# A change to a kernel

A Trainium2 kernel in raw Bass. Each change is traced through the code before it is run; then its result is given, and at the end why.

## The inputs

From the reference program:

~~~python
D_MODEL = 1024
BATCH = 1
SEQ = 256
DEPTH = 2
N_MEM = 256
DN_HEADS = 4
DN_DK = 128
DN_DV = 128
DN_CONV = 4
DN_CHUNK = 64
SWA_HEADS = 8
SWA_KV_HEADS = 2
SWA_DH = 64
WINDOW = 128
XA_HEADS = 4
XA_DH = 128
D_FF = 2816
N_BRANCH = 3
BRANCH_W = 512
DEEPNORM_ALPHA = (2 * DEPTH) ** 0.25
DEEPNORM_BETA = (8 * DEPTH) ** -0.25
LN_EPS = 1e-5
RMS_EPS = 1e-6
NEG_INF = -1e30
IN_SPLITS = (DN_HEADS * DN_DK, DN_HEADS * DN_DK, DN_HEADS * DN_DV, DN_HEADS, DN_HEADS,
             DN_HEADS * DN_DV, SWA_HEADS * SWA_DH, SWA_KV_HEADS * SWA_DH, SWA_KV_HEADS * SWA_DH,
             XA_HEADS * XA_DH, N_BRANCH * D_MODEL)
D_IN = sum(IN_SPLITS)
VALUE_SEGMENTS = (2, 8)
GROUP_WIDTH = D_MODEL // 4
N_GROUPS = 5
MIX_WIDTH = N_GROUPS * GROUP_WIDTH
POOL_WINDOWS = (2, 4, 8, 16)
POOL_CH = GROUP_WIDTH // len(POOL_WINDOWS)
CONV_WIDTH = 31
SHORT_CONV_WIDTH = 3
DIFF_HEADS = 4
DIFF_HEAD_DIM = GROUP_WIDTH // (2 * DIFF_HEADS)
MEM_HEADS = 4
Q_BLOCK = 128
PEER_HEADS = 8
def setup_inputs(seed=0):
    out = dict(first_inputs(seed))
    for name, value in second_inputs(seed + 1).items():
        if name != "x":
            out[name + "_2"] = value
    return out
def setup_inputs(seed=0):
    import zlib
    import numpy as np
    out = dict(_drawn_inputs(seed))
    spreads = {}
    factors = {'mem': 4.434,
     'mem_ln_g': 8.0,
     'mem_ln_b': 8.0,
     'dn_a_log': 2.8,
     'dn_norm_w': 8.0,
     'swa_sinks': 8.0,
     'w_mem_kv': 3.291,
     'conv_ln_g_2': 5.393,
     'conv_ln_b_2': 5.619,
     'diff_qk_norm_2': 5.92,
     'diff_subln_2': 6.026,
     'mem_norm_2': 4.252,
     'mem_qk_norm_2': 4.002,
     'group_norm_2': 2.775,
     'norm_ffn_2': 7.8}
    for name, (base, spread) in spreads.items():
        noise = np.random.default_rng([zlib.crc32(name.encode()), seed]).standard_normal(out[name].shape)
        drawn = base * np.exp(spread * noise) if base else spread * noise
        out[name] = __import__('jax').numpy.asarray(drawn.astype(out[name].dtype))
    for name, factor in factors.items():
        out[name] = (out[name] * factor).astype(out[name].dtype)
    return out
~~~

## The kernel

This version passes the check below. Parts that the changes do not touch are left out, as marked.

~~~python
import math
from contextlib import ExitStack
import numpy as np
import concourse.bass as bass
from concourse import mybir
F32 = mybir.dt.float32
U32 = mybir.dt.uint32
ALU = mybir.AluOpType
ACT = mybir.ActivationFunctionType
AX = mybir.AxisListType
P = 128
D = 1024
KC = D // P
T = 256
TT = T // P
DEPTH = 2
# ... lines 17 to 19 left out
CHUNK = 64
SW_HEADS = 8
SW_DH = 64
# ... lines 23 to 26 left out
BLOCKS = 16
SLAB = BLOCKS * P
RING = 3
# ... lines 30 to 38 left out
WIN_AT = MEM_AT + MEM_SLABS
# ... lines 40 to 42 left out
SLABS = FFN2_AT + GU_SLABS + DOWN_SLABS
REVS = SLABS // RING
TAIL = SLABS % RING
SKIP = (RING - TAIL) % RING
# ... lines 47 to 62 left out
    def __init__(self, sem, per_layer, before=0):
        self.sem, self.per_layer, self.before = sem, per_layer, before
    def at(self, layer, n):
        return layer * self.per_layer + (self.before + n)
class Steps:
    def __init__(self, eng, sem):
        self.eng, self.sem, self.n = eng, sem, 0
    def restart(self):
        self.eng.sem_clear(self.sem)
        self.n = 0
    def did(self, instruction):
        instruction.then_inc(self.sem, 1)
        self.n += 1
    def join(self):
        self.eng.wait_ge(self.sem, self.n)
# ... lines 78 to 83 left out
def first_block(nc, x, x_in, stream, wba, params, memT, mem_ln, consts):
    used = []
    with ExitStack() as ctx:
        def sb(name, *shape):
            return ctx.enter_context(nc.sbuf_tensor(name, [P, *shape], F32))
# ... lines 89 to 91 left out
        def sig(name, per_layer, before=0):
            return Signal(sem(name), per_layer, before)
        bank = [ctx.enter_context(nc.psum_tensor(f"bank{i}", [P, 512], F32)) for i in range(8)]
# ... lines 95 to 103 left out
        arena = sb("arena", 24 * T)
# ... lines 105 to 112 left out
        eps = sb("eps", 2)
# ... lines 114 to 149 left out
        def c_(name, n=P):
            return cst[:, CONST_AT[name]:CONST_AT[name] + n]
# ... lines 152 to 154 left out
        slab_done = sig("slab_done", SLABS + SKIP, RING)
# ... lines 156 to 189 left out
        tok_done = sig("tok_done", 4)
        tok_ready = sig("tok_ready", 4)
# ... lines 192 to 256 left out
        def _(pe):
# ... lines 258 to 279 left out
            def ffn(l, f, at):
                whole = GU_SLABS // RING
                with pe.Fori(0, whole) as i:
                    pe.wait_ge(x_ready.sem, x_ready.at(l, 2 * f * KC))
                    for jj in range(RING):
                        slot = slab_loaded[jj]
# ... lines 286 to 313 left out
            with pe.Fori(0, DEPTH) as l:
# ... lines 315 to 337 left out
                def project(w):
                    weights = slab(l, WIN_AT + w)
# ... lines 340 to 560 left out
        def _(act):
# ... lines 562 to 587 left out
            with act.Fori(0, DEPTH) as l:
# ... lines 589 to 650 left out
                for i in range(4):
                    act.wait_ge(l2_done.sem, l2_done.at(l, i + 1))
                    fn(sq[:, 2 * i:2 * i + 2, :].rearrange("p c t -> p (c t)"), bank[3 + i][:, :], ACT.Sqrt,
                       bias=eps[:, 1:2]).then_inc(l2_std.sem, 1)
# ... lines 655 to 659 left out
                for kv in range(2):
                    rows = slice(kv * SW_DH, (kv + 1) * SW_DH)
# ... lines 662 to 685 left out
                for h in range(HEADS):
                    act.wait_ge(xa_max.sem, xa_max.at(l, h + 1))
                    for qt in range(TT):
                        n = 2 * h + qt
                        fn(prob[:, n * T:n * T + T], bank[ATT[h]][:, qt * T:qt * T + T], ACT.Exp,
                           bias=sm[:, 1, n:n + 1], scale=P ** -0.5,
                           accum_out=sm[:, 2, n:n + 1]).then_inc(xa_exp.sem, 1)
# ... lines 693 to 710 left out
                for h in range(SW_HEADS):
                    for qt in range(TT):
                        a, b = (0, P) if qt == 0 else (P, 3 * P)
                        n = SW_HEADS * qt + h
                        part = prob[:, h * 3 * P + a:h * 3 * P + b]
                        fn(part, part, ACT.Exp, bias=sm[:, 1, n:n + 1],
                           accum_out=sm[:, 2, n:n + 1]).then_inc(sw_exp.sem, 1)
                fn(sm[:, 5, :], sm[:, 4, :], ACT.Exp).then_inc(sw_exp.sem, 1)
                for i in range(2):
                    act.wait_ge(o_ms.sem, o_ms.at(l, i + 1))
                    fn(Y[:, i].rearrange("p h c -> p (h c)"), bank[3 + i][:, :], ACT.Sqrt,
                       bias=eps[:, 1:2]).then_inc(o_std.sem, 1)
# ... lines 723 to 739 left out
        def _(dve):
            v = nc.vector
            step = Steps(dve, dve_step)
            def norm_center(l, n):
                dve.wait_ge(ln_mean.sem, ln_mean.at(l, n + 1))
                for half in range(2):
                    part = y[:, 4 * half:4 * half + 4, :]
# ... lines 747 to 755 left out
            def residual(l, n, pair, b):
                part = slice(2 * pair, 2 * pair + 2)
# ... lines 758 to 795 left out
            with dve.Fori(0, DEPTH) as l:
# ... lines 797 to 839 left out
                    last = v.tensor_tensor(bdiag[:, tt], heads("ident"), row(0, tt), ALU.mult)
# ... lines 841 to 843 left out
                for t in range(3 * HEADS):
# ... lines 845 to 848 left out
                    src, acc = pad[:, w % 3, t % 2, :], conv[:, t % 2, :]
# ... lines 850 to 921 left out
                    step.did(v.tensor_tensor(Y[:, tt], heads("ident"), lt[:, tt], ALU.subtract))
                    dve.wait_ge(lq_done.sem, lq_done.at(l, tt + 1))
                    v.tensor_tensor(X[:, tt], heads("ident"), bank[3 + tt][:, :].rearrange("p (h c) -> p h c", h=HEADS),
                                    ALU.subtract).then_inc(xy_ready.sem, 1)
# ... lines 926 to 948 left out
                def new_values(n):
# ... lines 950 to 952 left out
                    rows = slice(half * CHUNK, P)
# ... lines 954 to 1037 left out
                for pair in range(OUT_SLABS):
                    dve.wait_ge(slab_done.sem, slab_done.at(l, OUT_AT + pair + 1))
# ... lines 1040 to 1047 left out
GT = GROUP // P
N_GROUPS = 5
EPS2 = 1e-6
POOL_EDGE = 8
# ... lines 1052 to 1056 left out
PEER_HEADS, KEYS, TOPK = 8, 128, 16
EXPERTS = KEYS * KEYS
S_MEMK, S_MEMV, S_DQ, S_DK, S_UM, S_DV, S_GATE, S_CONV, S_POOL, S_H, S_BG, S_CG = range(12)
MIX_USES = 12
S_OUT = 12
OUT2_BLOCKS = N_GROUPS * GT * KC
S_KEYS = S_OUT + OUT2_BLOCKS // BLOCKS
S_WQ = S_KEYS + 1
# ... lines 1065 to 1072 stand in the diff
POOL_RCOUNT = ALIBI + DF_HEADS * TT * T
IND32 = POOL_RCOUNT + GT * T
# ... lines 1075 to 1086 left out
M_GROUP = _cols(N_GROUPS * GT)
M_LAM, M_1LAM, M_BASE = (_cols(1) for _ in range(3))
# ... lines 1089 to 1095 stand in the diff
        def sem(name):
            return ctx.enter_context(nc.semaphore("b_" + name))
        def sig(name, per_layer, before=0):
            return Signal(sem(name), per_layer, before)
        bank = [ctx.enter_context(nc.psum_tensor(f"pbank{i}", [P, 512], F32)) for i in range(8)]
# ... lines 1101 to 1104 left out
        xn = sb("xn", KC, T)
        memh = sb("memh", KC, T)
        qall = sb("qall", PEER_HEADS, 2, T)
        flat_q = qall[:, :, :, :].rearrange("p h j t -> p (h j t)")
        memg = flat_q[:, 0:8 * T].rearrange("p (c t) -> p c t", t=T)
        qk = flat_q[:, 8 * T:16 * T].rearrange("p (n t) -> p n t", t=GT * T)
        sq = sb("sq2", KC, T)
# ... lines 1112 to 1147 stand in the diff
        masked = sb("masked", TOPK * TOPK)
        top = sb("top", 2, TOPK)
        topi = sb("topi", 2, TOPK, dt=U32)
        cand = sb("cand", TOPK, TOPK)
        best = sb("best", TT, TOPK)
        besti = sb("besti", TOPK, dt=U32)
# ... lines 1154 to 1167 stand in the diff
        prm_loaded = sig("prm_loaded", 16)
        slab_loaded = [sig(f"slab_loaded{k}", 16 * len(range(k, SLABS2, RING2))) for k in range(RING2)]
        slab_done = sig("slab_done", SLABS2 + SKIP2, RING2)
# ... lines 1171 to 1173 left out
        xn_ready = sig("xn_ready", 2 * KC, KC)
# ... lines 1175 to 1217 left out
        cat_ready = sig("cat_ready", N_GROUPS * GT)
        out_done = sig("out_done", 3)
        x_mixed = sig("x_mixed", 4)
# ... lines 1221 to 1239 stand in the diff
        stored = sem("stored")
        zeroed = sem("zeroed")
# ... lines 1242 to 1247 left out
        def _(sp):
            sp.sem_inc(slab_done.sem, RING2)
            sp.dma_start(cst[:, :], consts).then_inc(in_loaded, 16)
            sp.dma_start(memh[:, :, :], mem2T).then_inc(in_loaded, 16)
            whole = SLABS2 // RING2
            with sp.Fori(0, DEPTH) as l:
                with sp.Fori(0, whole) as rev:
                    for k in range(RING2):
                        sp.wait_ge(slab_done.sem, l * slab_done.per_layer + rev * RING2 + (k + 1))
                        sp.dma_start(ring[:, k].rearrange("p b n -> p (b n)"),
                                     stream[l * SLABS2 + rev * RING2 + k]).then_inc(slab_loaded[k].sem, 16)
                for k in range(SLABS2 % RING2):
# ... lines 1260 to 1268 stand in the diff
            tr = nc.tensor.transpose
            def slab(l, s):
# ... lines 1271 to 1284 left out
            def by_token(out_, w, lhs):
                for tt in range(TT):
                    for k in range(KC):
                        last = mm(out_[:, tt * GROUP:tt * GROUP + GROUP], lhs[:, k, tt * P:tt * P + P],
# ... lines 1289 to 1295 stand in the diff
                def project(u):
                    w = slab(l, u)
# ... lines 1298 to 1301 left out
                    last.then_inc(slab_done.sem, 1)
# ... lines 1303 to 1306 left out
                pe.wait_ge(xn_ready.sem, xn_ready.at(l, KC))
# ... lines 1308 to 1400 left out
                for pair in range(KC // 2):
                    if pair == BANKS:
                        pe.wait_ge(x_mixed.sem, x_mixed.at(l, 1))
                    for half in range(2):
                        for k in range(N_GROUPS * GT):
# ... lines 1406 to 1412 left out
                            if n % BLOCKS == 0:
                                last.then_inc(slab_done.sem, 1)
                    if pair < KC // 2 - 1:
# ... lines 1416 to 1471 stand in the diff
            step = Steps(act, act_step)
            def squares(l, n, src, ready=None):
# ... lines 1474 to 1478 left out
            def root(l, n):
                act.wait_ge(rms_done.sem, rms_done.at(l, n + 1))
                fn(std[:, :], stat[:, 0:T], ACT.Sqrt, bias=eps[:, 0:1]).then_inc(rms_std.sem, 1)
# ... lines 1482 to 1485 left out
            with act.Fori(0, DEPTH) as l:
                step.restart()
                act.wait_ge(x_done.sem, x_done.at(l, 0))
                act.dma_start(prm[:, :], params[l]).then_inc(prm_loaded.sem, 16)
# ... lines 1490 to 1492 left out
                act.wait_ge(xn_ready.sem, xn_ready.at(l, 0))
# ... lines 1494 to 1497 left out
                def projected(u):
                    act.wait_ge(slab_done.sem, slab_done.at(l, u + 1))
# ... lines 1500 to 1518 left out
                for i in range(4):
                    act.wait_ge(qk_ms.sem, qk_ms.at(l, i + 1))
                    fn(sq[:, 2 * i:2 * i + 2, :].rearrange("p c t -> p (c t)"), bank[3 + i][:, :], ACT.Sqrt,
                       bias=eps[:, 0:1]).then_inc(qk_std.sem, 1)
# ... lines 1523 to 1530 left out
                for n in range(16):
                    fn(ds[:, n, :], ds[:, n, :], ACT.Exp, bias=sm[:, 1, n:n + 1],
                       accum_out=sm[:, 2, n:n + 1]).then_inc(ds_exp.sem, 1)
# ... lines 1534 to 1544 left out
                for h in range(DF_HEADS):
                    act.wait_ge(dt_done.sem, dt_done.at(l, h + 1))
                    fn(dT[:, 4 * h:4 * h + 4, :].rearrange("p b q -> p (b q)"), bank[3 + h][:, :],
                       ACT.Copy).then_inc(dt_copied.sem, 1)
                act.wait_ge(do_done.sem, do_done.at(l, 1))
                fn(sq[:, 0:2, :].rearrange("p c t -> p (c t)"), bank[1][:, :], ACT.Square).then_inc(do_sq.sem, 1)
                fn(cat[:, 4:6, :].rearrange("p c t -> p (c t)"), bank[1][:, :], ACT.Copy).then_inc(do_copied.sem, 1)
                for h in range(MA_HEADS):
                    act.wait_ge(mt_done.sem, mt_done.at(l, h + 1))
                    fn(mT[:, 4 * h:4 * h + 4, :].rearrange("p b q -> p (b q)"), bank[3 + h][:, :],
                       ACT.Copy).then_inc(mt_copied.sem, 1)
                act.wait_ge(ccentered.sem, ccentered.at(l, 1))
                fn(csq[:, :, :], cv[:, :, :], ACT.Square).then_inc(csq_ready.sem, 1)
                act.wait_ge(cvar_done.sem, cvar_done.at(l, 1))
                fn(std[:, :], stat[:, T:2 * T], ACT.Sqrt, bias=eps[:, 0:1]).then_inc(cstd.sem, 1)
                act.wait_ge(do_ms.sem, do_ms.at(l, 1))
                fn(sq[:, 2:4, :].rearrange("p c t -> p (c t)"), bank[3][:, :], ACT.Sqrt,
                   bias=eps[:, 0:1]).then_inc(do_std.sem, 1)
                act.wait_ge(mo_done.sem, mo_done.at(l, 1))
                fn(cat[:, 8:10, :].rearrange("p c t -> p (c t)"), bank[2][:, :], ACT.Copy).then_inc(cat_act.sem, 1)
                for i in range(GT):
                    act.wait_ge(cscaled.sem, cscaled.at(l, i + 1))
                    fn(cv[:, i, :], cv[:, i, :], ACT.Silu, bias=prm[:, M_CB + i:M_CB + i + 1]).then_inc(csilu.sem, 1)
                act.wait_ge(pw_done.sem, pw_done.at(l, 1))
                fn(cat[:, 2:4, :].rearrange("p c t -> p (c t)"), bank[0][:, :], ACT.Copy).then_inc(cat_act.sem, 1)
                act.wait_ge(cat_act.sem, cat_act.at(l, 3))
                act.wait_ge(cat_dve.sem, cat_dve.at(l, 2))
                fn(arena[:, 0:N_GROUPS * GT * T], cat[:, :, :].rearrange("p c t -> p (c t)"), ACT.Square).then_inc(cat_sq.sem, 1)
                for k in range(3):
                    act.wait_ge(cat_ms.sem, cat_ms.at(l, k + 1))
                    n = min(2, N_GROUPS - 2 * k) * T
                    at = (N_GROUPS * GT + 2 * k) * T
                    fn(arena[:, at:at + n], bank[4 + k][:, 0:n], ACT.Sqrt, bias=eps[:, 0:1]).then_inc(cat_std.sem, 1)
                squares(l, 1, x, x_mixed)
                root(l, 1)
# ... lines 1580 to 1624 stand in the diff
            step = Steps(dve, dve_step)
            stt = v.scalar_tensor_tensor
# ... lines 1627 to 1630 left out
            def normed(l, n, gains):
                over_root(l, n)
                for c in range(KC):
# ... lines 1634 to 1640 stand in the diff
                v.memset(zero[:], 0.0)
            v.memset(eps[:, 1:2], 0.0)
            v.memset(eps[:, 0:1], EPS2).then_inc(zeroed, 1)
            over_root(0, -1)
            for c in range(KC):
                v.tensor_tensor(memh[:, c, :], memh[:, c, :], rstd[:, :], ALU.mult).then_inc(xn_ready.sem, 1)
            with dve.Fori(0, DEPTH) as l:
# ... lines 1648 to 1670 left out
                dve.wait_ge(slab_done.sem, slab_done.at(l, S_CONV + 1))
# ... lines 1672 to 1766 left out
                for pair in range(KC // 2):
                    if pair < KC // 2 - 1:
                        dve.wait_ge(out_done.sem, out_done.at(l, pair + 1))
                    else:
                        dve.wait_ge(slab_done.sem, slab_done.at(l, S_KEYS))
                    v.tensor_tensor(x[:, 2 * pair:2 * pair + 2, :], x[:, 2 * pair:2 * pair + 2, :],
                                    bank[pair % BANKS][:, :].rearrange("p (c t) -> p c t", c=2),
                                    ALU.add).then_inc(x_mixed.sem, 1)
                normed(l, 1, M_FFN)
                def top16(src, width, mask, val, pos):
# ... lines 1777 to 1786 left out
                        step.did(v.max(val[i][:, 8:16], mask[i]))
                    step.join()
# ... lines 1789 to 1795 stand in the diff
                        dve.sem_inc(sc_read.sem, 1)
                    halves = [scores[:, 0:KEYS], scores[:, KEYS:2 * KEYS]]
                    top16(halves, KEYS, [masked[:, 0:KEYS], masked[:, KEYS:2 * KEYS]], [top[:, 0, :], top[:, 1, :]],
                          [topi[:, 0, :], topi[:, 1, :]])
                    step.did(v.tensor_tensor(cand[:, :, :], top[:, 0, :].unsqueeze(2).broadcast_to([P, TOPK, TOPK]),
# ... lines 1801 to 1807 stand in the diff
                    step.join()
                    iota = cst[:, IOTA16:IOTA16 + TOPK].unsqueeze(1).unsqueeze(1).broadcast_to([P, 2, TOPK, TOPK])
                    step.did(v.tensor_tensor(hot[:, :, :, :], digit[:, :, :].unsqueeze(3).broadcast_to([P, 2, TOPK, TOPK]), iota,
                                             ALU.is_equal))
                    step.join()
                    step.did(v.tensor_tensor(hot[:, :, :, :], hot[:, :, :, :],
                                             topi[:, :, :].unsqueeze(2).broadcast_to([P, 2, TOPK, TOPK]), ALU.mult))
                    step.join()
                    step.did(v.tensor_reduce(pick[:, :, :], hot[:, :, :, :], AX.X, ALU.add))
# ... lines 1817 to 1880 stand in the diff
                W = POOL_EDGE + T + POOL_EDGE
                src = stream_free[S_POOL % BANKS]
                pool.wait_ge(src.sem, src.at(l, S_POOL // BANKS + 1))
                s2, s4, s8 = psum2[:, 0], psum2[:, 1], psum2[:, 2]
# ... lines 1885 to 1893 left out
                for parts, i, s in ((slice(0, half), 0, s2), (slice(half, P), 0, s4), (slice(0, half), 1, s8), (slice(half, P), 1, s2)):
                    at = POOL_RCOUNT + i * T
                    step.did(g.tensor_tensor(pooled[parts, i, :], s[parts, i, POOL_EDGE:POOL_EDGE + T], cst[parts, at:at + T], ALU.mult))
                step.join()
                g.tensor_tensor(pooled[:, :, :], pooled[:, :, :], pp[:, :, POOL_EDGE:POOL_EDGE + T], ALU.subtract).then_inc(pool_ready.sem, 1)
# ... lines 1899 to 1939 stand in the diff
def by_partition(v):
    return np.asarray(v).reshape(-1, P).T
def sw_order(offset=0):
    return np.concatenate([offset + h * SW_DH + np.arange(SW_DH) for i in range(4) for h in (i, i + 4)])
# ... lines 1944 to 1949 left out
        for at, name in ((FFN1_AT, "ffn1"), (FFN2_AT, "ffn2")):
# ... lines 1951 to 1974 left out
        out.append(np.concatenate(cols, axis=1))
# ... lines 1976 to 1987 left out
    return np.concatenate([np.asarray(m[n], np.float32) for n in CONSTS] + [(s < CHUNK).astype(np.float32),
                                                                          (s >= CHUNK).astype(np.float32)], axis=1)
# ... lines 1990 to 2006 left out
        at = {S_POOL: 0, S_CONV: 256, S_GATE: 512, S_DQ: 768, S_DK: 1024, S_H: 1536, S_BG: 1792, S_CG: 2048, S_UM: 2304}
# ... lines 2008 to 2022 left out
        for at, name in ((M_NORM, "norm_mix_2"), (M_MEM, "mem_norm_2"), (M_FFN, "norm_ffn_2"), (M_PSCALE, "pool_scale_2"),
                         (M_CG, "conv_ln_g_2"), (M_CB, "conv_ln_b_2"), (M_GROUP, "group_norm_2")):
            cols = by_partition(a[name][l])
            o[:, at:at + cols.shape[1]] = cols
        for at, name, taps in ((M_DW, "conv_dw_2", TAPS), (M_SW, "sconv_w_2", S_TAPS)):
            o[:, at:at + GT * taps] = np.asarray(a[name][l]).reshape(taps, GT, P).transpose(2, 1, 0).reshape(P, GT * taps)
        for at, g in ((M_DQ, a["diff_qk_norm_2"][l][0]), (M_DK, a["diff_qk_norm_2"][l][1]), (M_SUB, a["diff_subln_2"][l]),
                      (M_MQ, a["mem_qk_norm_2"][l][0]), (M_MK, a["mem_qk_norm_2"][l][1])):
# ... lines 2031 to 2041 left out
def shape_constants_2():
# ... lines 2043 to 2049 left out
        half = [np.minimum(t + w // 2, T) - np.maximum(t - w // 2, 0) for w in (2 << (2 * i), 4 << (2 * i))]
        cols.append(1.0 / np.repeat(np.stack(half), P // 2, axis=0))
    cols += [s // 32 == np.arange(4)[None, :], s // 64 == np.arange(2)[None, :], np.broadcast_to(np.arange(TOPK), (P, TOPK))]
    return np.concatenate([np.asarray(m, np.float32) for m in cols], axis=1)
def second_arrays(a):
    return {
# ... lines 2056 to 2067 stand in the diff
    from concourse.bass_utils import run_bass_kernel_spmd as _run
    arrays = {n: np.ascontiguousarray(m) for n, m in {**first_arrays(a), **second_arrays(a)}.items()}
# ... lines 2070 to 2075 left out
~~~

## The check

Each version is built for the chip and then run in the instruction-level simulator with its race detector on. The run must end, and the outputs must be finite and agree with the reference within bounds. A version can fail by a data race, a semaphore race, a deadlock, NaN or inf, wrong values, a read of memory that it has not written, or a refusal by the build. The simulator fills memory that was never written with NaN and refuses most reads of bytes that still belong to an earlier tile. The race detector takes semaphore waits and drains, with what follows from them, as order. Queue order serves between TensorE's matmuls and transposes, except in the row-tile case below; on another engine it does not order a compute instruction's write after an earlier compute instruction's read, whatever the distance. It also counts as data races, when nothing orders them, two engines on one PSUM bank and 32-partition quadrant, reads included; two matmuls from different row tiles of one tiling mode into one bank and quadrant; and two Pool instructions in which different Q7 cores both read or both write the same 16 partitions, the cores being counted from each operand's start partition. A wait on an engine's compute instruction covers its earlier compute instructions. Most reads of SBUF or PSUM bytes last written under another tensor's name are refused, padding included.

## Change 1, to the kernel above

~~~diff
--- before.py
+++ after.py
@@ -1065,8 +1065,11 @@
 SLABS2 = S_WQ + PEER_HEADS
 RING2 = 4
 SKIP2 = (RING2 - SLABS2 % RING2) % RING2
-ROWS = 4
 PER_HEAD = TT * TOPK
+GATHERS = PEER_HEADS * PER_HEAD
+SLOTS = 8
+DIAGS = 4
+WQ_AT = {2 + 5 * j: 2 + j for j in range(PEER_HEADS - 2)}
 C2 = ["ident", "mean_d", "mean_group", "mean32", "mean64"]
 C2_AT = {name: P * i for i, name in enumerate(C2)}
 ALIBI = P * len(C2)
@@ -1089,7 +1092,7 @@
 M_LP = _cols(4 * DF_DH)
 M_POOLW, M_PW = _cols(GT * P), _cols(GT * GT * P)
 M_COLS = _AT
-def second_block(nc, x, stream, params, mem2T, consts, peer_u, peer_v, out):
+def second_block(nc, x, stream, params, mem2T, consts, peer_uv, out):
     with ExitStack() as ctx:
         def sb(name, *shape, dt=F32):
             return ctx.enter_context(nc.sbuf_tensor(name, [P, *shape], dt))
@@ -1112,36 +1115,31 @@
         std = sb("std2", T)
         rstd = sb("rstd2", T)
         eps = sb("eps2", 2)
-        arena = sb("arena2", 48 * T)
+        edged = GT * (POOL_EDGE + T + POOL_EDGE)
+        arena = sb("arena2", 68 * T + 3 * edged)
         ds = arena[:, 0:16 * T].rearrange("p (n k) -> p n k", k=T)
         pm = arena[:, 16 * T:24 * T].rearrange("p (n k) -> p n k", k=T)
         dT = arena[:, 24 * T:32 * T].rearrange("p (b q) -> p b q", q=P)
         mT = arena[:, 32 * T:40 * T].rearrange("p (b q) -> p b q", q=P)
         kz = arena[:, 40 * T:48 * T].rearrange("p (n k) -> p n k", k=T)
-        u_rows = arena[:, 0:16 * T].rearrange("p (s d) -> p s d", d=D)
-        v_rows = arena[:, 16 * T:32 * T].rearrange("p (s d) -> p s d", d=D)
-        tok = arena[:, 32 * T:40 * T].rearrange("p (t d) -> p t d", d=D)
+        cat = arena[:, 48 * T:58 * T].rearrange("p (c t) -> p c t", t=T)
+        sh, sbg, csq, cv = (arena[:, n * T:(n + GT) * T].rearrange("p (a t) -> p a t", t=T) for n in (58, 60, 62, 64))
+        sg = arena[:, 66 * T:68 * T]
+        psum2 = arena[:, 68 * T:68 * T + 3 * edged].rearrange("p (n a t) -> p n a t", n=3, a=GT)
+        rows = arena[:, 0:64 * T].rearrange("p (s d) -> p s d", d=2 * D)
+        tok = arena[:, 64 * T:72 * T].rearrange("p (t d) -> p t d", d=D)
         acc = tok
+        diag = sb("diag", DIAGS, P)
         mkz = sb("mkz", 4, T)
         dvz = sb("dvz", TT, DF_HEADS, P)
         mvz = sb("mvz", TT, MA_HEADS, P)
         pp = sb("pp", GT, POOL_EDGE + T + POOL_EDGE)
-        psum2 = sb("psum2", 3, GT, POOL_EDGE + T + POOL_EDGE)
         pooled = sb("pooled", GT, T)
-        sg = sb("sg", GT * T)
         cpad = sb("cpad", GT, TAPS - 1 + T)
-        cv = sb("cv", GT, T)
-        csq = sb("csq", GT, T)
         spad = sb("spad", GT, S_TAPS - 1 + T)
-        sh = sb("sh", GT, T)
-        sbg = sb("sbg", GT, T)
-        scv = sg[:, :].rearrange("p (a t) -> p a t", a=GT)
-        cat = sb("cat", N_GROUPS * GT, T)
-        diag = [arena[:, 40 * T:48 * T].rearrange("p (k n) -> p k n", n=P),
-                cat[:, 0:8, :].rearrange("p c t -> p (c t)").rearrange("p (k n) -> p k n", n=P)]
+        scv = sg.rearrange("p (a t) -> p a t", a=GT)
         sm = sb("sm2", 8, 16)
         lam = sb("lam", 8)
-        qcur = sb("qcur", 2, T)
         subk = sq[:, :, :].rearrange("p c t -> p (c t)")
         junk = sb("junk", 2 * DF_DH)
         scores = sb("scores", 2 * KEYS)
@@ -1154,14 +1152,11 @@
         digit = sb("digit", 2, TOPK, dt=U32)
         hot = sb("hot", 2, TOPK, TOPK)
         pick = sb("pick", 2, TOPK)
-        idx_next = sb("idx_next", TT, TOPK, dt=U32)
-        idx_u = sb("idx_u", 2, TT, TOPK, dt=U32)
-        idx_v = sb("idx_v", 2, TT, TOPK, dt=U32)
-        soft = sb("soft", TT, TOPK)
-        gate = sb("gate", TT, TOPK)
-        gsum = sb("gsum", TT, 3)
+        idx = sb("idx", 2, TT, TOPK, dt=U32)
+        soft = sb("soft", 2, TT, TOPK)
+        gate = sb("gate", 2, TT, TOPK)
+        gsum = sb("gsum", 2, TT, 3)
         dots = sb("dots", TT, TOPK)
-        wgt = sb("wgt", TT, TOPK)
         def c_(name):
             return cst[:, C2_AT[name]:C2_AT[name] + P]
         in_loaded = sem("in_loaded")
@@ -1221,19 +1216,16 @@
         tok_done = sig("tok_done", 4)
         tok_ready = sig("tok_ready", 4)
         wq_copied = sig("wq_copied", PEER_HEADS)
-        qcur_ready = sig("qcur_ready", PEER_HEADS)
-        sc_done = sig("sc_done", PEER_HEADS, 1)
+        sc_done = sig("sc_done", PEER_HEADS)
         sc_read = sig("sc_read", PEER_HEADS, 1)
         best_ready = sig("best_ready", TT * PEER_HEADS)
         gate_exp = sig("gate_exp", TT * PEER_HEADS)
         idx_ready = sig("idx_ready", TT * PEER_HEADS)
-        idx_taken = sig("idx_taken", PEER_HEADS, 1)
-        u_loaded = [sig(f"u_loaded{k}", 16 * PEER_HEADS * PER_HEAD // ROWS) for k in range(ROWS)]
-        v_loaded = [sig(f"v_loaded{k}", 16 * PEER_HEADS * PER_HEAD // ROWS) for k in range(ROWS)]
-        u_used = sig("u_used", PEER_HEADS * PER_HEAD, ROWS)
-        v_used = sig("v_used", PEER_HEADS * PER_HEAD, PER_HEAD)
-        diag_ready = sig("diag_ready", TT * PEER_HEADS)
-        gelu_ready = sig("gelu_ready", TT * PEER_HEADS)
+        row_loaded = [sig(f"row_loaded{k}", 16 * GATHERS // SLOTS) for k in range(SLOTS)]
+        u_used = sig("u_used", GATHERS)
+        gelu_ready = sig("gelu_ready", GATHERS // 2)
+        diag_ready = sig("diag_ready", GATHERS)
+        v_used = sig("v_used", GATHERS, SLOTS)
         acc_ready = sig("acc_ready", 4)
         accT_done = sig("accT_done", 4)
         x_done = sig("x_done", 4, 1)
@@ -1260,9 +1252,10 @@
                     sp.wait_ge(slab_done.sem, l * slab_done.per_layer + (whole * RING2 + k + 1))
                     sp.dma_start(ring[:, k].rearrange("p b n -> p (b n)"),
                                  stream[l * SLABS2 + (whole * RING2 + k)]).then_inc(slab_loaded[k].sem, 16)
-            sp.wait_ge(x_done.sem, x_done.at(DEPTH - 1, 4))
-            sp.dma_start(out, x[:, :, :]).then_inc(stored, 16)
-            sp.wait_ge(stored, 16)
+            for tt in range(TT):
+                sp.wait_ge(x_done.sem, x_done.at(DEPTH - 1, 2 * tt + 2))
+                sp.dma_start(out[:, :, tt * P:tt * P + P], x[:, :, tt * P:tt * P + P]).then_inc(stored, 16)
+            sp.wait_ge(stored, 16 * TT)
         @block.tensor
         def _(pe):
             mm = nc.tensor.matmul
@@ -1289,7 +1282,6 @@
                                   w[:, 2 * k:2 * k + 2, :].rearrange("p b n -> p (b n)"),
                                   start=(k == 0), stop=(k == KC - 1))
                 return last
-            pe.sem_inc(sc_done.sem, 1)
             pe.wait_ge(in_loaded, 32)
             mean_squares(0, -1)
             with pe.Fori(0, DEPTH) as l:
@@ -1416,56 +1408,53 @@
                         last.then_inc(out_done.sem, 1)
                 mean_squares(l, 1)
                 def score(h):
-                    pe.wait_ge(tok_ready.sem, tok_ready.at(l, 4))
-                    pe.wait_ge(qcur_ready.sem, l * qcur_ready.per_layer + h + 1)
-                    pe.wait_ge(sc_read.sem, l * sc_read.per_layer + h + sc_read.before)
+                    pe.wait_ge(wq_copied.sem, wq_copied.at(l, h + 1))
+                    pe.wait_ge(sc_read.sem, sc_read.at(l, h))
                     for tt in range(TT):
                         for j in range(2):
-                            last = mm(bank[3][:, (2 * tt + j) * P:(2 * tt + j) * P + P], qcur[:, j, tt * P:tt * P + P],
-                                      subk[:, bass.ds(h * (2 * KEYS) + j * KEYS, KEYS)], start=True, stop=True)
+                            last = mm(bank[3][:, (2 * tt + j) * P:(2 * tt + j) * P + P], qall[:, h, j, tt * P:tt * P + P],
+                                      subk[:, (2 * h + j) * KEYS:(2 * h + j + 1) * KEYS], start=True, stop=True)
                     last.then_inc(sc_done.sem, 1)
-                pe.wait_ge(xn_ready.sem, xn_ready.at(l, 2 * KC))
-                pe.wait_ge(x_mixed.sem, x_mixed.at(l, 4))
-                pe.wait_ge(slab_done.sem, slab_done.at(l, S_KEYS + 1))
-                for h in range(PEER_HEADS):
+                def query(h):
                     w = slab(l, S_WQ + h)
                     if h >= BANKS:
                         pe.wait_ge(wq_copied.sem, wq_copied.at(l, h - BANKS + 1))
                     two_tiles(bank[h % BANKS], w, xn).then_inc(slab_done.sem, 1 + SKIP2 * (h == PEER_HEADS - 1))
-                    if h == 0:
-                        for n in range(4):
-                            for b in range(4):
-                                tt, c = n // 2, 4 * (n % 2) + b
-                                last = tr(bank[3 + n][:, b * P:b * P + P], xn[:, c, tt * P:tt * P + P], c_("ident"))
-                            last.then_inc(tok_done.sem, 1)
-                    elif h in (1, 4):
-                        score(h // 4)
-                def add_rows(h, ends=False):
-                    for n in range(PER_HEAD):
-                        tt, k = n // TOPK, n % TOPK
-                        if k == 0:
-                            pe.wait_ge(diag_ready.sem, l * diag_ready.per_layer + h * TT + (tt + 1))
-                        s = v_loaded[n % ROWS]
-                        pe.wait_ge(s.sem, l * s.per_layer + h * (16 * PER_HEAD // ROWS) + (16 * (n // ROWS) + 16))
-                        for half in range(2):
-                            last = mm(bank[4 + 2 * tt + half][:, :], diag[tt][:, k, :], v_rows[:, n % ROWS, 512 * half:512 * half + 512],
-                                      start=False, stop=ends and k == TOPK - 1)
-                        last.then_inc(v_used.sem, 1)
+                def to_channels(tt):
+                    for j in range(2):
+                        pe.wait_ge(acc_ready.sem, acc_ready.at(l, 2 * tt + 2))
+                        for b in range(4):
+                            c = 4 * j + b
+                            last = tr(bank[2 * tt + j][:, b * P:b * P + P], acc[:, tt, c * P:c * P + P], c_("ident"))
+                        last.then_inc(accT_done.sem, 1)
+                pe.wait_ge(xn_ready.sem, xn_ready.at(l, 2 * KC))
+                pe.wait_ge(x_mixed.sem, x_mixed.at(l, 4))
+                pe.wait_ge(slab_done.sem, slab_done.at(l, S_KEYS + 1))
+                query(0)
                 for n in range(4):
-                    mm(bank[4 + n][:, :], c_("ident"), eps[:, 1:2].broadcast_to([P, 512]), start=True, stop=False)
-                with pe.Fori(0, PEER_HEADS - 2) as h:
-                    score(h + 2)
-                    add_rows(h)
-                add_rows(PEER_HEADS - 2)
-                add_rows(PEER_HEADS - 1, True)
-                pe.wait_ge(acc_ready.sem, acc_ready.at(l, 4))
-                for n in range(4):
-                    if n == 3:
-                        pe.wait_ge(x_done.sem, x_done.at(l, 1))
                     for b in range(4):
-                        c, tt = 2 * n + b // 2, b % 2
-                        last = tr(bank[4 + n % 3][:, b * P:b * P + P], acc[:, tt, c * P:c * P + P], c_("ident"))
-                    last.then_inc(accT_done.sem, 1)
+                        tt, c = n // 2, 4 * (n % 2) + b
+                        last = tr(bank[4 + n][:, b * P:b * P + P], xn[:, c, tt * P:tt * P + P], c_("ident"))
+                    last.then_inc(tok_done.sem, 1)
+                score(0)
+                query(1)
+                for n in range(GATHERS):
+                    h, tt, k = n // PER_HEAD, n // TOPK % TT, n % TOPK
+                    if n % PER_HEAD == 0 and h < PEER_HEADS - 1:
+                        score(h + 1)
+                    if n in WQ_AT:
+                        query(WQ_AT[n])
+                    if n == 0:
+                        pe.wait_ge(tok_ready.sem, tok_ready.at(l, 4))
+                    if n == GATHERS - TOPK // 2:
+                        to_channels(0)
+                    pe.wait_ge(diag_ready.sem, diag_ready.at(l, n + 1))
+                    for half in range(2):
+                        last = mm(bank[4 + 2 * tt + half][:, :], diag[:, n % DIAGS, :],
+                                  rows[:, n % SLOTS, D + 512 * half:D + 512 * half + 512],
+                                  start=(h == 0 and k == 0), stop=(h == PEER_HEADS - 1 and k == TOPK - 1))
+                    last.then_inc(v_used.sem, 1)
+                to_channels(1)
         @block.scalar
         def _(act):
             fn = nc.scalar.activation
@@ -1580,45 +1569,39 @@
                 loaded = slab_loaded[S_KEYS % RING2]
                 act.wait_ge(loaded.sem, loaded.at(l, 16 * (S_KEYS // RING2 + 1)))
                 fn(subk[:, :], ring[:, S_KEYS % RING2].rearrange("p b n -> p (b n)"), ACT.Copy).then_inc(slab_done.sem, 1)
-                def queries(h, copied=PEER_HEADS):
-                    act.wait_ge(wq_copied.sem, wq_copied.at(l, copied))
-                    act.wait_ge(sc_done.sem, l * sc_done.per_layer + h + sc_done.before)
-                    fn(qcur[:, :, :].rearrange("p j t -> p (j t)"),
-                       qall[:, :, :, :].rearrange("p h j t -> p (h j t)")[:, bass.ds(h * (2 * T), 2 * T)],
-                       ACT.Copy).then_inc(qcur_ready.sem, 1)
-                def softmax_exp(h, tt):
-                    act.wait_ge(best_ready.sem, l * best_ready.per_layer + h * TT + (tt + 1))
-                    fn(gate[:, tt, :], best[:, tt, :], ACT.Exp, bias=gsum[:, tt, 0:1],
-                       accum_out=gsum[:, tt, 1:2]).then_inc(gate_exp.sem, 1)
-                def gelu(h, tt):
-                    act.wait_ge(u_used.sem, l * u_used.per_layer + h * PER_HEAD + (u_used.before + TOPK * (tt + 1)))
-                    fn(dots[:, tt, :], dots[:, tt, :], ACT.Gelu).then_inc(gelu_ready.sem, 1)
-                for h in range(PEER_HEADS):
+                def query(h):
                     act.wait_ge(slab_done.sem, slab_done.at(l, S_WQ + h + 1))
                     fn(qall[:, h].rearrange("p j t -> p (j t)"), bank[h % BANKS][:, :], ACT.Copy).then_inc(wq_copied.sem, 1)
-                    if h == 0:
-                        queries(0, 1)
-                        for n in range(4):
-                            act.wait_ge(tok_done.sem, tok_done.at(l, n + 1))
-                            fn(tok[:, n // 2, 512 * (n % 2):512 * (n % 2) + 512], bank[3 + n][:, :],
-                               ACT.Copy).then_inc(tok_ready.sem, 1)
-                    elif h == 2:
-                        queries(1, 2)
-                    elif h in (4, 5):
-                        softmax_exp(0, h - 4)
+                def softmax_exp(h, tt):
+                    act.wait_ge(best_ready.sem, best_ready.at(l, h * TT + tt + 1))
+                    fn(gate[:, h % 2, tt, :], best[:, tt, :], ACT.Exp, bias=gsum[:, h % 2, tt, 0:1],
+                       accum_out=gsum[:, h % 2, tt, 1:2]).then_inc(gate_exp.sem, 1)
+                def to_tokens(tt, half):
+                    act.wait_ge(v_used.sem, v_used.at(l, GATHERS - TOPK * (1 - tt)))
+                    fn(acc[:, tt, 512 * half:512 * half + 512], bank[4 + 2 * tt + half][:, :],
+                       ACT.Copy).then_inc(acc_ready.sem, 1)
+                query(0)
+                for n in range(4):
+                    act.wait_ge(tok_done.sem, tok_done.at(l, n + 1))
+                    fn(tok[:, n // 2, 512 * (n % 2):512 * (n % 2) + 512], bank[4 + n][:, :],
+                       ACT.Copy).then_inc(tok_ready.sem, 1)
+                query(1)
                 for tt in range(TT):
-                    softmax_exp(1, tt)
-                    gelu(0, tt)
-                with act.Fori(0, PEER_HEADS - 2) as h:
-                    queries(h + 2)
-                    for tt in range(TT):
-                        softmax_exp(h + 2, tt)
-                        gelu(h + 1, tt)
-                for tt in range(TT):
-                    gelu(PEER_HEADS - 1, tt)
-                act.wait_ge(v_used.sem, v_used.at(l, v_used.per_layer))
-                for n in range(4):
-                    fn(acc[:, n // 2, 512 * (n % 2):512 * (n % 2) + 512], bank[4 + n][:, :], ACT.Copy).then_inc(acc_ready.sem, 1)
+                    softmax_exp(0, tt)
+                for pair in range(GATHERS // 2):
+                    n = 2 * pair
+                    h, tt, k = n // PER_HEAD, n // TOPK % TT, n % TOPK
+                    act.wait_ge(u_used.sem, u_used.at(l, n + 2))
+                    fn(dots[:, tt, k:k + 2], dots[:, tt, k:k + 2], ACT.Gelu).then_inc(gelu_ready.sem, 1)
+                    for at in (n, n + 1):
+                        if at - 3 in WQ_AT:
+                            query(WQ_AT[at - 3])
+                    if k == TOPK // 2 - 2 and h < PEER_HEADS - 1:
+                        softmax_exp(h + 1, tt)
+                    if n == GATHERS - 3 * TOPK // 4:
+                        to_tokens(0, 0)
+                        to_tokens(0, 1)
+                to_tokens(1, 0)
         @block.vector
         def _(dve):
             v = nc.vector
@@ -1634,7 +1617,6 @@
                     stt(xn[:, c, :], x[:, c, :], prm[:, gains + c:gains + c + 1], rstd[:, :], ALU.mult,
                         ALU.mult).then_inc(xn_ready.sem, 1)
             dve.sem_inc(sc_read.sem, 1)
-            dve.sem_inc(u_used.sem, u_used.before)
             dve.sem_inc(v_used.sem, v_used.before)
             dve.sem_inc(x_done.sem, 1)
             for zero in (cpad, spad, pp, dvz, mvz):
@@ -1789,7 +1771,7 @@
                     for i in range(n):
                         step.did(v.max_index(pos[i][:, 8:16], val[i][:, 8:16], mask[i]))
                 def topk(h, tt):
-                    dve.wait_ge(sc_done.sem, l * sc_done.per_layer + h + (sc_done.before + 1))
+                    dve.wait_ge(sc_done.sem, sc_done.at(l, h + 1))
                     step.did(v.tensor_copy(scores[:, :], bank[3][:, 2 * KEYS * tt:2 * KEYS * (tt + 1)]))
                     step.join()
                     if tt == 1:
@@ -1801,7 +1783,7 @@
                                              top[:, 1, :].unsqueeze(1).broadcast_to([P, TOPK, TOPK]), ALU.add))
                     step.join()
                     top16([cand[:, :, :].rearrange("p a b -> p (a b)")], TOPK * TOPK, [masked[:, :]], [best[:, tt, :]], [besti[:, :]])
-                    v.tensor_scalar(gsum[:, tt, 0:1], best[:, tt, 0:1], -1.0, None, ALU.mult).then_inc(best_ready.sem, 1)
+                    v.tensor_scalar(gsum[:, h % 2, tt, 0:1], best[:, tt, 0:1], -1.0, None, ALU.mult).then_inc(best_ready.sem, 1)
                     step.join()
                     step.did(v.tensor_scalar(digit[:, 0, :], besti[:, :], 4, None, ALU.logical_shift_right))
                     step.did(v.tensor_scalar(digit[:, 1, :], besti[:, :], TOPK - 1, None, ALU.bitwise_and))
@@ -1817,64 +1799,61 @@
                     step.join()
                     step.did(v.tensor_scalar(pick[:, 1, :], pick[:, 1, :], prm[:, M_BASE:M_BASE + 1], None, ALU.add))
                     step.join()
-                    dve.wait_ge(idx_taken.sem, l * idx_taken.per_layer + h + idx_taken.before)
-                    stt(idx_next[:, tt, :], pick[:, 0, :], float(KEYS), pick[:, 1, :], ALU.mult, ALU.add).then_inc(idx_ready.sem, 1)
-                def products(h, tt, part=range(TOPK)):
-                    for k in part:
-                        n = tt * TOPK + k
-                        s = u_loaded[n % ROWS]
-                        dve.wait_ge(s.sem, l * s.per_layer + h * (16 * PER_HEAD // ROWS) + (16 * (n // ROWS) + 16))
-                        u = u_rows[:, n % ROWS, :]
-                        v.tensor_tensor_reduce(u, u, tok[:, tt, :], 1.0, 0.0, ALU.mult, ALU.add,
-                                               dots[:, tt, k:k + 1]).then_inc(u_used.sem, 1)
+                    stt(idx[:, h % 2, tt, :], pick[:, 0, :], float(KEYS), pick[:, 1, :], ALU.mult, ALU.add).then_inc(idx_ready.sem, 1)
                 def softmax(h, tt):
-                    dve.wait_ge(gate_exp.sem, l * gate_exp.per_layer + h * TT + (tt + 1))
-                    step.did(v.reciprocal(gsum[:, tt, 2:3], gsum[:, tt, 1:2]))
+                    dve.wait_ge(gate_exp.sem, gate_exp.at(l, h * TT + tt + 1))
+                    total, r = gsum[:, h % 2, tt, 1:2], gsum[:, h % 2, tt, 2:3]
+                    step.did(v.reciprocal(r, total))
                     step.join()
-                    step.did(v.tensor_scalar(soft[:, tt, :], gate[:, tt, :], gsum[:, tt, 2:3], None, ALU.mult))
+                    step.did(v.tensor_scalar(soft[:, h % 2, tt, :], gate[:, h % 2, tt, :], r, None, ALU.mult))
                     step.join()
-                def weights(h, tt):
-                    dve.wait_ge(gelu_ready.sem, l * gelu_ready.per_layer + h * TT + (tt + 1))
-                    step.did(v.tensor_tensor(wgt[:, tt, :], soft[:, tt, :], dots[:, tt, :], ALU.mult))
-                    step.join()
-                    dve.wait_ge(v_used.sem, l * v_used.per_layer + h * PER_HEAD + TOPK * (tt + 1))
-                    v.tensor_tensor(diag[tt], c_("ident").unsqueeze(1).broadcast_to([P, TOPK, P]),
-                                    wgt[:, tt, :].unsqueeze(2).broadcast_to([P, TOPK, P]), ALU.mult).then_inc(diag_ready.sem, 1)
-                def head(h):
-                    first, second = range(TOPK // 2), range(TOPK // 2, TOPK)
-                    for tt in range(TT):
-                        products(h, tt, first)
-                        if tt == 1:
-                            weights(h, 0)
-                        softmax(h, tt)
-                        topk(h + 1, tt)
-                        products(h, tt, second)
-                    weights(h, 1)
-                dve.wait_ge(tok_ready.sem, tok_ready.at(l, 4))
+                def product(n):
+                    tt, k, slot = n // TOPK % TT, n % TOPK, n % SLOTS
+                    loaded = row_loaded[slot]
+                    dve.wait_ge(loaded.sem, loaded.at(l, 16 * (n // SLOTS + 1)))
+                    u = rows[:, slot, 0:D]
+                    v.tensor_tensor_reduce(u, u, tok[:, tt, :], 1.0, 0.0, ALU.mult, ALU.add,
+                                           dots[:, tt, k:k + 1]).then_inc(u_used.sem, 1)
+                def weigh(n):
+                    h, tt, k = n // PER_HEAD, n // TOPK % TT, n % TOPK
+                    dve.wait_ge(gelu_ready.sem, gelu_ready.at(l, n // 2 + 1))
+                    dve.wait_ge(v_used.sem, v_used.at(l, n - DIAGS + 1))
+                    v.tensor_scalar(diag[:, n % DIAGS, :], c_("ident"), dots[:, tt, k:k + 1], soft[:, h % 2, tt, k:k + 1],
+                                    ALU.mult, ALU.mult).then_inc(diag_ready.sem, 1)
+                def add_channels(tt):
+                    for j in range(2):
+                        dve.wait_ge(accT_done.sem, accT_done.at(l, 2 * tt + j + 1))
+                        part = x[:, 4 * j:4 * j + 4, tt * P:tt * P + P]
+                        v.tensor_tensor(part, part, bank[2 * tt + j][:, :].rearrange("p (c t) -> p c t", c=4),
+                                        ALU.add).then_inc(x_done.sem, 1)
                 topk(0, 0)
                 topk(0, 1)
-                head(0)
-                step.join()
-                with dve.Fori(0, PEER_HEADS - 2) as h:
-                    step.restart()
-                    head(h + 1)
-                    step.join()
-                step.restart()
+                dve.wait_ge(tok_ready.sem, tok_ready.at(l, 4))
                 for tt in range(TT):
-                    softmax(PEER_HEADS - 1, tt)
-                    products(PEER_HEADS - 1, tt)
-                for tt in range(TT):
-                    weights(PEER_HEADS - 1, tt)
-                for n in range(4):
-                    dve.wait_ge(accT_done.sem, accT_done.at(l, n + 1))
-                    v.tensor_tensor(x[:, 2 * n:2 * n + 2, :], x[:, 2 * n:2 * n + 2, :],
-                                    bank[4 + n % 3][:, :].rearrange("p (c t) -> p c t", c=2), ALU.add).then_inc(x_done.sem, 1)
+                    softmax(0, tt)
+                for n in range(GATHERS):
+                    h, tt, k = n // PER_HEAD, n // TOPK % TT, n % TOPK
+                    product(n)
+                    if n % 2 == 1 and n > 2:
+                        weigh(n - 3)
+                        weigh(n - 2)
+                    if h < PEER_HEADS - 1:
+                        if k == TOPK // 2 - 1:
+                            topk(h + 1, tt)
+                        if k == 3 * TOPK // 4 - 1:
+                            softmax(h + 1, tt)
+                    if n == GATHERS - TOPK // 4:
+                        add_channels(0)
+                weigh(GATHERS - 2)
+                weigh(GATHERS - 1)
+                dve.wait_ge(v_used.sem, v_used.at(l, GATHERS))
+                v.tensor_copy(acc[:, 1, 512:1024], bank[7][:, :]).then_inc(acc_ready.sem, 1)
+                add_channels(1)
                 step.join()
         @block.gpsimd
         def _(pool):
             g = nc.gpsimd
             step = Steps(pool, pool_step)
-            pool.sem_inc(idx_taken.sem, 1)
             pool.wait_ge(zeroed, 1)
             with pool.Fori(0, DEPTH) as l:
                 step.restart()
@@ -1899,41 +1878,14 @@
                 def passed(signal, value):
                     pool.wait_ge(signal.sem, value)
                     pool.sem_inc(pool_passed, 1)
-                def numbers(h, turn):
-                    passed(idx_ready, l * idx_ready.per_layer + h * TT + TT)
-                    g.tensor_copy(idx_u[:, turn], idx_next[:, :, :]).then_inc(idx_taken.sem, 1)
-                    passed(idx_taken, l * idx_taken.per_layer + h + (idx_taken.before + 1))
-                def gather(table, idx, place, n, loaded):
-                    g.indirect_dma_start(out=place[:, n % ROWS, :], out_offset=None, in_=table,
-                                         in_offset=bass.IndirectOffsetOnAxis(ap=idx[:, n // TOPK, n % TOPK:n % TOPK + 1], axis=0)
-                                         ).then_inc(loaded[n % ROWS].sem, 16)
-                def gather_u(h, turn, n):
-                    passed(u_used, l * u_used.per_layer + h * PER_HEAD + (u_used.before - ROWS + n + 1))
-                    gather(peer_u, idx_u[:, turn], u_rows, n, u_loaded)
-                def gather_v(h, turn, n):
-                    passed(v_used, l * v_used.per_layer + h * PER_HEAD + (v_used.before - ROWS + n + 1))
-                    gather(peer_v, idx_v[:, turn], v_rows, n, v_loaded)
-                def keep(turn):
-                    step.did(g.tensor_copy(idx_v[:, turn], idx_u[:, turn]))
-                    step.join()
-                def gathers(h, turn):
-                    keep(turn)
-                    numbers(h + 1, 1 - turn)
-                    for n in range(PER_HEAD):
-                        gather_u(h + 1, 1 - turn, n)
-                        gather_v(h, turn, n)
-                numbers(0, 0)
-                for n in range(PER_HEAD):
-                    gather_u(0, 0, n)
-                with pool.Fori(0, PEER_HEADS // 2 - 1) as pair:
-                    step.restart()
-                    for turn in range(2):
-                        gathers(pair * 2 + turn, turn)
-                step.restart()
-                gathers(PEER_HEADS - 2, 0)
-                keep(1)
-                for n in range(PER_HEAD):
-                    gather_v(PEER_HEADS - 1, 1, n)
+                for n in range(GATHERS):
+                    h, tt, k = n // PER_HEAD, n // TOPK % TT, n % TOPK
+                    if k == 0:
+                        passed(idx_ready, idx_ready.at(l, h * TT + tt + 1))
+                    passed(v_used, v_used.at(l, n - SLOTS + 1))
+                    g.indirect_dma_start(out=rows[:, n % SLOTS, :], out_offset=None, in_=peer_uv,
+                                         in_offset=bass.IndirectOffsetOnAxis(ap=idx[:, h % 2, tt, k:k + 1], axis=0)
+                                         ).then_inc(row_loaded[n % SLOTS].sem, 16)
 def tiles_of(w):
     k, n = w.shape
     return w.reshape(k // P, P, n // P, P).transpose(2, 1, 0, 3)
@@ -2056,12 +2008,12 @@
         "stream_2": slab_stream_2(a), "params_2": layer_params_2(a),
         "memT_2": np.ascontiguousarray(np.asarray(a["mem_2"])[0].reshape(T, KC, P).transpose(2, 1, 0)),
         "consts_2": shape_constants_2(),
-        "table_u": np.asarray(a["peer_u_2"]).reshape(DEPTH * EXPERTS, D), "table_v": np.asarray(a["peer_v_2"]).reshape(DEPTH * EXPERTS, D),
+        "table_uv": np.concatenate([np.asarray(a["peer_u_2"]), np.asarray(a["peer_v_2"])], axis=2).reshape(DEPTH * EXPERTS, 2 * D),
     }
 def build_program(nc, ap):
     with nc.sbuf_tensor("x_keep", [P, KC, T], F32) as x:
         first_block(nc, x, ap["x_in"], ap["stream"], ap["wba"], ap["params"], ap["memT"], ap["mem_ln"], ap["consts"])
-        second_block(nc, x, ap["stream_2"], ap["params_2"], ap["memT_2"], ap["consts_2"], ap["table_u"], ap["table_v"], ap["out"])
+        second_block(nc, x, ap["stream_2"], ap["params_2"], ap["memT_2"], ap["consts_2"], ap["table_uv"], ap["out"])
 def kernel(**a):
     import concourse.bacc as _bacc
     from concourse import mybir as _mybir
~~~

### Trace

**Step 1. Hunks in order.**
1. Constants: GATHERS = 8·32 = 256, SLOTS 8, DIAGS 4, WQ_AT {2:2, 7:3, 12:4, 17:5, 22:6, 27:7}. ROWS goes.
2. Signature: one table, `peer_uv`.
3. Buffers: `arena2` grows and absorbs cat, sh, sbg, csq, cv, sg, psum2. `rows` is 0:64T, `tok`/`acc` 64T:72T, `diag` is new, qcur goes.
4. idx, soft, gate, gsum get a head parity. wgt, idx_u, idx_v, idx_next go.
5. Signals: sc_done loses `before`. row_loaded, u_used, gelu_ready, diag_ready, v_used are recounted.
6. SP: two output stores.
7. PE: unrolled gather loop, queries inside it, transposes into banks 4..7 and 0..3.
8. ACT: queries, exp, pairwise Gelu, `to_tokens`.
9. DVE: u_used seed removed, topk/softmax/product/weigh/add_channels, one PSUM copy.
10. Pool: 256 gathers.
11. Host: concatenated table and call.

**Step 2. Space and extents.** T = 256, edged = 2·272 = 544. The arena goes from 49152 B to (17408+1632)·4 = 76160 B, +27008. Removed: psum2 6528, sg/cv/csq/sh/sbg 10240, cat 10240, qcur 2048, together 29056. diag adds 2048. The sum is zero, and the small index buffers shrink slightly. `tok` ends at 72T = 18432, inside 19040. `rows` is 8·2048 = 64T exactly. The views carry one name, arena2, so the rule on names is not touched.

**Step 3. Can the first gathers overwrite live mixer data?** Rows 0:64T cover ds through csq. Pool waits `idx_ready.at(l, 1)`, incremented by DVE after topk(0,0), which waited sc_done from PE. PE had waited x_mixed 4 and xn_ready 2·KC, and had issued its cat matmuls earlier. ACT's reads precede `wq_copied`, which score(0) waits for. All readers of 0:64T lie behind idx_ready.

`tok` overlaps cv, sg and psum2's first 4T. ACT writes it after `tok_done`, which PE gives after xn_ready. Pool's last psum2 read is joined before pool_ready; the PE line consuming pooled is left out, but cat (and so x_mixed) depends on it.

**Step 4. Layer 1 writes into the arena.** ACT begins with `x_done.at(1, 0)` = 5, meaning all four adds of layer 0. Pool waits for `stream_free` of layer 1 before psum2, behind layer 1 projections. DVE itself waited accT_done 4 and v_used 256. kz keeps its offset; the old diag[0] also overwrote 40T:48T each layer, so its per-layer rewriting is not newly required.

**Step 5. Slots.** v_used is seeded with 8. Pool n=0 waits 1, n=7 waits 8, n=8 waits 9, i.e. matmul 0. n=255 waits 256, matmul 247. At layer 1, n=0 waits 257. Does matmul n-8 also protect the u half? PE waited `diag_ready.at(l, n+1)`, whose weigh follows product(n) on DVE; a wait covers earlier instructions of that engine. Does PE see v landed without its own row wait? DVE waited `row_loaded`, 16·(n//8+1), 512 per layer, before product(n), and diag_ready passes that order on. One DMA is in flight per slot semaphore, so the DMA page's warning about shared counts does not apply.

**Step 6. diag, dots, soft.** weigh(n) waits v_used.at(l, n-3): 5 at n=0, 9 at n=4, so matmul 0 released slot 0. weigh(n) waits gelu pair n//2+1; trip n=3 runs weigh(0), weigh(1) with pair 1 ready. product(n+32) rewrites the same dots column: weigh(n)'s read is behind a v_used wait, so a DVE write after a DVE read is ordered. softmax(h+1) writes the soft parity last read in head h-1, also behind v_used. The two scalars of `tensor_scalar` are both F32 [P,1], which the Vector page requires to match in dtype.

**Step 7. idx, gate, gsum, best.** DVE writes idx for head h+2 in trips 32(h+1)+7 and +23; the gathers of head h were all awaited by products. best[:, tt] is rewritten after softmax(h, tt) waited gate_exp. Gate parity for h+2 is written after best_ready, which follows softmax(h)'s joined read. These close.

**Step 8. PE, ACT and DVE cycles.** Start: query(0), transposes, score(0) after wq_copied 1, query(1); ACT follows query(0), tok, query(1), exp. DVE topk(0,·) gives sc_read 2, which score(1) waits for. Middle: at n=17 query(5) waits wq_copied 3; ACT runs query(2) in pair n=4, when PE's n=2 needs only diags 0 and 1, given in DVE trip 3. At k=6 ACT waits best_ready after Gelu of k=7; DVE trip k=7 needs only older Gelus for weigh(4), weigh(5), then topk. No cycle. score(h+1) at 32h waits for the reading in topk(h,1), already at trip 32(h-1)+23.

**Step 9. End of the layer.** Matmul 239 needs weigh(239), in trip 241. ACT pair n=244 waits v_used 240 and copies banks 4, 5 into acc[:,0]; products on tok[:,0] ended at 239. PE at n=248 waits acc_ready 2 and needs diags through 247, given in trip 249. DVE reaches add_channels(0) after product(252), whose row needs matmul 244. No cycle there either.

Can DVE's acc_ready increment meet the wait for 2? It follows v_used 256, after PE passed that wait. Value 4 requires every one of the four. Banks 0 to 3: ACT's query reads and topk's bank 3 read precede acc_ready. Bank 3's DVE readers precede DVE's own acc_ready increment, needed for 4.

**Step 10. PSUM.** Banks 4..7 hold token transposes, released by tok_ready 4 before n=0. n=0 starts banks 4, 5; n=16 starts 6, 7; each start covers all 128 partitions and 512 columns. Stops are at 239 and 255. Queries use banks 0..2, scores bank 3, so no open group shares a bank. ACT copies bank 6 while DVE copies bank 7. If bank 7 holds `stat`, ACT's root read is behind xn_ready.

**Step 11. Results, output and step counters.** Transposes write channel c=4j+b for token tile tt, and the add uses the same order. SP stores tile 0 after two adds while DVE writes tile 1's disjoint columns; `stored` 32 waits for both. Each table row is u then v, 2D wide, matching rows' D offset. The host shape of peer_u_2 is unprinted; axis=2 fits a [DEPTH, EXPERTS, D] array. qall now feeds score directly, slice (h, j), the same data as the old qcur. DVE steps end with `step.join()`, and Pool's steps are joined before pooled.

**Step 12. Weighing.** No fault is met. The riskiest access is the gather over a live slot, closed by `passed(v_used, v_used.at(l, n - SLOTS + 1))`. Residual doubt lies in left-out lines that might bind `rows` or use a removed name. The forecast is a pass.

Verdict before the run: it passes the check (chance of passing: 86 in 100).

### Result

The version passed the check. It also gave the right result on a Trainium2 chip.

## Why change 1 passed

A near version failed with a semaphore race:

~~~text
SemaphoreRace: PE (I-4349) increments semaphore 193:b_slab_done from 22 to 23 and is not ordered after SP (I-11930)'s wait for it >= 22, which can be met by Activation (I-6070) (incremented it to 22) and also by this update: on hardware the wait may pass after either.
~~~

From that version to this one:

~~~diff
--- before.py
+++ after.py
@@ -1430,4 +1430,5 @@
                 pe.wait_ge(xn_ready.sem, xn_ready.at(l, 2 * KC))
                 pe.wait_ge(x_mixed.sem, x_mixed.at(l, 4))
+                pe.wait_ge(slab_done.sem, slab_done.at(l, S_KEYS + 1))
                 query(0)
                 for n in range(4):
@@ -1436,5 +1437,4 @@
                         last = tr(bank[4 + n][:, b * P:b * P + P], xn[:, c, tt * P:tt * P + P], c_("ident"))
                     last.then_inc(tok_done.sem, 1)
-                pe.wait_ge(slab_done.sem, slab_done.at(l, S_KEYS + 1))
                 score(0)
                 query(1)
~~~

The easy break is the shared count `slab_done`. With RING2 = 4 as seed and S_KEYS = 17, slabs 0 to 16 bring it to 21 in layer 0. The increment from 21 to 22 must be Activation's, on the copy of the key slab into `subk`. SP's wait for 22 precedes its load of slab 21 into slot 1, the slot that still holds slab 17, the keys.

In the passing version `pe.wait_ge(slab_done.sem, slab_done.at(l, S_KEYS + 1))` stands before `query(0)`, so query(0)'s increment, 22 to 23, comes only after Activation's.

The near version put that wait after query(0) and the token transposes. `score(0)`'s read of `subk` was still protected, by its wait for `wq_copied`, but query(0) could increment first. This is the message: PE's 22 to 23 is not ordered after SP's wait for 22, which either update can meet. On that order (not run) SP may overwrite the keys while Activation reads them.

The deciding rule lies behind the message: an increment that a `>=` wait does not count, but that could also meet it in place of one that it counts, must be ordered after that wait or after the increments that the wait counts. The kernel before the change had the same wait before its h == 0 query; the rewrite kept it.

The trace in hindsight. The forecast was right. But the trace never examined the count on which the near version failed. Step 8 lists "query(0), transposes, score(0) after wq_copied 1" and leaves out the `slab_done` wait in front, so its pass rests partly on an unexamined place. Recounts that hold include the zero space sum, gather 255 waiting for 256, and weigh(4) waiting for 9. Steps 5, 6 and 9 soundly close the slot, diag and accumulator reuse. Step 3's link from `pooled` to x_mixed, step 8's bank count and step 10's "If bank 7 holds `stat`" rest on left-out lines. The result settles step 12's doubt about a left-out user of a removed name, and step 11's about the host table's shape.

To carry over. When a change moves instructions that increment a semaphore shared by several engines, count which increment produces each value a third engine waits for. Check that each increment beyond that value is ordered after the third engine's wait or after the increments that it counts, and not only that the data is ready before it is read.
